# A change to a kernel

A Trainium2 kernel in Tile for eight cores. Each change is traced through the code before it is run; then its result is given, and at the end why.

## The inputs

From the reference program:

~~~python
D_MODEL = 1024
BATCH = 1
SEQ = 1024
DEPTH = 1
HEAD_DIM = 64
DIFF_HEADS = 4
DIFF_VDIM = 2 * HEAD_DIM
DIFF_QK_WIDTH = DIFF_HEADS * 2 * HEAD_DIM
DIFF_WIDTH = DIFF_HEADS * DIFF_VDIM
NA_HEADS = 8
NA_WIDTH = NA_HEADS * HEAD_DIM
MIX_WIDTH = DIFF_WIDTH + NA_WIDTH
IN_COLS = 2 * DIFF_QK_WIDTH + DIFF_WIDTH + 3 * NA_WIDTH
GRID_W = 64
NA_ROWS = 8
NA_COLS = 16
MEM_TOKENS = 256
MEM_HEADS = 4
MEM_HEAD_DIM = 64
MEM_WIDTH = MEM_HEADS * MEM_HEAD_DIM
N_EXPERTS = 32
TOP_K = 4
D_FF = 1024
SWIGLU_LIMIT = 7.0
SWIGLU_ALPHA = 1.702
Q_BLOCK = 128
MOE_BLOCK = 128
RMS_EPS = 1e-5
kernel_name = "hybrid_diffattn_natten_moe_encoder"
_drawn_inputs = setup_float32
def setup_float32(seed: int = 0) -> dict:
    key = jax.random.key(0)
    ks = jax.random.split(key, 24)
    L = DEPTH
    nrm = lambda k, shape, s: jax.random.normal(k, shape, jnp.float32) * s
    gain = lambda k, shape: 1.0 + nrm(k, shape, 0.05)
    return {
        "x": nrm(ks[0], (BATCH, SEQ, D_MODEL), 1.0),
        "mem": nrm(ks[1], (BATCH, MEM_TOKENS, D_MODEL), 1.0),
        "norm_mix_g": gain(ks[2], (L, D_MODEL)),
        "w_in": nrm(ks[3], (L, D_MODEL, IN_COLS), D_MODEL ** -0.5),
        "lambda_q1": nrm(ks[4], (L, HEAD_DIM), 0.1),
        "lambda_k1": nrm(ks[5], (L, HEAD_DIM), 0.1),
        "lambda_q2": nrm(ks[6], (L, HEAD_DIM), 0.1),
        "lambda_k2": nrm(ks[7], (L, HEAD_DIM), 0.1),
        "subln_g": gain(ks[8], (L, DIFF_VDIM)),
        "rpb": nrm(ks[9], (L, NA_HEADS, 2 * NA_ROWS - 1, 2 * NA_COLS - 1), 0.1),
        "w_out": nrm(ks[10], (L, MIX_WIDTH, D_MODEL), MIX_WIDTH ** -0.5),
        "norm_mem_q_g": gain(ks[11], (L, D_MODEL)),
        "norm_mem_kv_g": gain(ks[12], (L, D_MODEL)),
        "w_mq": nrm(ks[13], (L, D_MODEL, MEM_WIDTH), D_MODEL ** -0.5),
        "w_mkv": nrm(ks[14], (L, D_MODEL, 2 * MEM_WIDTH), D_MODEL ** -0.5),
        "w_mo": nrm(ks[15], (L, MEM_WIDTH, D_MODEL), MEM_WIDTH ** -0.5),
        "norm_ffn_g": gain(ks[16], (L, D_MODEL)),
        "w_router": nrm(ks[17], (L, D_MODEL, N_EXPERTS), D_MODEL ** -0.5),
        "b_router": nrm(ks[18], (L, N_EXPERTS), 0.01),
        "w1": nrm(ks[19], (L, N_EXPERTS, D_MODEL, 2 * D_FF), D_MODEL ** -0.5),
        "b1": nrm(ks[20], (L, N_EXPERTS, 2 * D_FF), 0.01),
        "w2": nrm(ks[21], (L, N_EXPERTS, D_FF, D_MODEL), D_FF ** -0.5),
        "b2": nrm(ks[22], (L, N_EXPERTS, D_MODEL), 0.01),
        "norm_final_g": gain(ks[23], (D_MODEL,)),
    }
def setup_float32(seed=0):
    import zlib
    import numpy as np
    out = dict(_drawn_inputs(seed))
    spreads = {}
    factors = {'norm_mem_q_g': 2.988,
     'norm_mem_kv_g': 2.774,
     'b1': 23.273,
     'b2': 26.735,
     'b_router': 3.725}
    for name, (base, spread) in spreads.items():
        noise = np.random.default_rng([zlib.crc32(name.encode()), seed]).standard_normal(out[name].shape)
        drawn = base * np.exp(spread * noise) if base else spread * noise
        out[name] = __import__('jax').numpy.asarray(drawn.astype(out[name].dtype))
    for name, factor in factors.items():
        out[name] = (out[name] * factor).astype(out[name].dtype)
    return out
def setup_inputs():
    return {k: jnp.asarray(v).astype(jnp.bfloat16) for k, v in setup_float32(0).items()}
~~~

## The kernel

This version passes the check below. Parts that the changes do not touch are left out, as marked.

~~~python
from contextlib import ExitStack
import numpy as np
import ml_dtypes
from concourse import mybir, bass
from concourse.libnrt import PhysicalAddress, get_dma_mask_from_physical, logical_to_physical_core_id
F32 = mybir.dt.float32
BF = mybir.dt.bfloat16
HF = mybir.dt.float16
U32 = mybir.dt.uint32
ALU = mybir.AluOpType
ACT = mybir.ActivationFunctionType
AX = mybir.AxisListType
PSUM = bass.MemoryType.PSUM
DRAM = bass.MemoryType.DRAM
NEG = -1e30
GROUPS = [list(range(8))]
CAP = 256
HUGE = 1e30
TINY = 1e-20
EPS = 1e-5
TAKEN, NOTHING = -(2.0 ** 127), -(2.0 ** 126)
ARMS = 128 if all(logical_to_physical_core_id(i, 0, trn_type="TRN2") == logical_to_physical_core_id(i, 1, trn_type="TRN2") for i in range(128)) else 512
ORDER = mybir.DependencyInfo(mybir.DependencyClass.NoSync, mybir.DependencyReason.DATA)
SYNC = mybir.DependencyInfo(mybir.DependencyClass.Sync, mybir.DependencyReason.DATA)
LN8 = -2.0794415416798357
def input_shard_spec():
    e = ("core_a", "core_b", "hbm")
    return {
        "w1": (None, e, None, None),
        "b1": (None, e, None),
        "w2": (None, e, None, None),
        "b2": (None, e, None),
        "rpb": (None, e, None, None),
    }
def _consts():
    bf = ml_dtypes.bfloat16
    p = np.arange(128)
    ident = np.eye(128)
    strict = (p[:, None] < p[None, :]).astype(np.float32)
    ones = np.ones((128, 128))
    iota = np.broadcast_to(np.arange(1, CAP + 1), (128, CAP))
    qc = p % 64
    cs = np.clip(qc - 8, 0, 48)
    kc = np.arange(64)
    colmask = np.where((kc[None] >= cs[:, None]) & (kc[None] < cs[:, None] + 16), 0.0, NEG)
    cb = np.concatenate([strict, ones, iota, colmask], 1).astype(bf)
    tv = np.zeros((128, 8, 4, 3))
    tv[..., 0] = p[:, None, None] + 128 * np.arange(8)[None, :, None]
    tv[..., 2] = 1
    tv = tv.reshape(128, 96).astype(np.float16)
    cf = np.concatenate([ident, np.broadcast_to(np.arange(32), (128, 32)), 1024 + p[:, None], 1152 + p[:, None]], 1)
    pos = np.arange(1024)
    hi, lo = (pos // 128) * 128, pos % 128
    one = np.ones(1024)
    qrow = np.stack([np.stack([hi, lo, one, one]), -np.stack([hi, lo, one, one])]).astype(np.float16)
    krow, tri = [], []
    for h in range(4):
        s = 2.0 ** (-2 * (h + 1))
        krow.append(s * np.stack([one, one, -hi, -lo]))
        tri.append(-2 * s * np.maximum(p[:, None] - p[None, :], 0))
    return ident.astype(bf), cb, tv, cf.astype(np.float32), qrow, np.stack(krow).astype(np.float16), np.stack(tri).astype(bf)
def kernel(tc, ins, outs):
    nc = tc.nc
    PE, DV, SC, GP, SY = nc.tensor, nc.vector, nc.scalar, nc.gpsimd, nc.sync
    id_np, cb_np, tv_np, cf_np, qrow_np, krow_np, tri_np = _consts()
    id_d, cb_d, tv_d, cf_d, qrow_d, krow_d, tri_d = [nc.inline_tensor(a, name=f"const{i}") for i, a in enumerate((id_np, cb_np, tv_np, cf_np, qrow_np, krow_np, tri_np))]
    pid = nc.partition_id()
    hd = pid // 2
    ds = bass.ds
    with ExitStack() as es:
        dram = es.enter_context(tc.tile_pool(name="dram", bufs=1, space=DRAM))
        per = es.enter_context(tc.sbuf_pool(name="per", bufs=1))
        wp = es.enter_context(tc.sbuf_pool(name="wp", bufs=2))
        ps = es.enter_context(tc.psum_pool(name="ps", bufs=2))
        def psS(name):
            return ps.tile([128, 1024], F32, name=name, tag="S", bufs=2)
        def psB(name):
            return ps.tile([128, 512], F32, name=name, tag="b", bufs=4)
        def psT(name, dt=HF):
            return ps.tile([128, 1024], dt, name=name, tag="b", bufs=4)
        def warm(n, after=None, rows=None):
            pw = psB("warm")
            for i in range(n):
                mm = PE.matmul(pw[:], ident[:], cb[:, 0:512] if rows is None else rows, start=True, stop=True, skip_group_check=True)
                if after is not None:
                    tc.add_manual_dep(mm.ins, after.ins.name, ORDER, reason="not earlier")
        ident = per.tile([128, 128], BF, name="ident")
        idh = per.tile([128, 128], HF, name="idh")
        cb = per.tile([128, cb_np.shape[1]], BF, name="cb")
        tvb = per.tile([128, 96], HF, name="tvb")
        cf = per.tile([128, cf_np.shape[1]], F32, name="cf")
        strict = cb[:, 0:128]
        ones = cb[:, 128:256]
        iota = cb[:, 256:256 + CAP]
        colmask = cb[:, 256 + CAP:320 + CAP]
        iota32 = cf[:, 128:160]
        kst = per.tile([128, 2], F32, name="kst")
        x2 = per.tile([128, 1024], F32, name="x2")
        cols = per.tile([128, 121], F32, name="cols")
        gt = per.tile([128, 8, 4], F32, name="gt")
        partial = [dram.tile([1024 + CAP, 512], BF, name=f"partial{i}") for i in range(2)]
        hf_all = dram.tile([1024, 1024], HF, name="hf_all")
        rpd = dram.tile([64 * 1920], BF, name="rpd")
        pa_es = ExitStack()
        pa = pa_es.enter_context(tc.sbuf_pool(name="pa", bufs=1, reuse_waits="tile"))
        P = pa.tile([128, 8, 1024], BF, name="P")
        rows = pa.tile([121, 128], BF, name="rows")
        xown = pa.tile([128, 1024], BF, name="xown")
        win = pa.tile([128, 8, 448], BF, name="win", tag="W")
        rps = pa.tile([64, 15, 31], BF, name="rps")
        qall = pa.tile([128, 3, 1024], HF, name="qall", tag="Q")
        kall = pa.tile([128, 2, 1024], HF, name="kall", tag="K")
        qU, qL, qn = qall[:, 0, :], qall[:, 1, :], qall[:, 2, :]
        kT, kn = kall[:, 0, :], kall[:, 1, :]
        tri = pa.tile([128, 128], BF, name="tri")
        xnT = pa.tile([128, 8, 8, 128], HF, name="xnT", tag="B")
        v2 = pa.tile([128, 8, 256], HF, name="v2")
        o_recv = pa.tile([128, 8, 192], HF, name="o_recv")
        cc_es = ExitStack()
        cc = cc_es.enter_context(tc.collective(replica_groups=GROUPS, shared_outs=[xnT[:], v2[:], o_recv[:]], sems=4))
        def vec(t, r0, name, n):
            SY.dma_start(out=t[r0:r0 + n, :], in_=ins[name][0, :].rearrange("(k p) -> k p", p=128))
        SY.dma_start(out=xown[:], in_=ins["x"][0, ds(pid * 128, 128), :])
        SY.dma_start(out=ident[:], in_=id_d[:, :])
        vec(rows, 96, "norm_mix_g", 8)
        SY.dma_start(out=rps[:].rearrange("p a b -> p (a b)"), in_=ins["rpb"][0, 0, :, :].rearrange("a b -> (a b)").partition_broadcast(64))
        wi = ins["w_in"][0, :, :].rearrange("(k p) c -> p k c", p=128)
        for c0, n, off in ((0, 64, pid * 64), (64, 64, pid * 64 + 1536), (128, 64, pid * 64 + 512), (192, 64, pid * 64 + 2048)):
            SY.dma_start(out=win[:, :, c0:c0 + n], in_=wi[:, :, ds(off, n)])
        SC.preload_act_table_set("natural_log_exp_and_others")
        GP.memset(kst[:, 0:1], EPS)
        GP.memset(kst[:, 1:2], LN8)
        DV.tensor_copy(idh[:], ident[:])
        for t_ in (qall, kall):
            GP.memset(t_[64:128, :, :], 0.0)
        def act_table(name, after):
            pre = SC.preload_act_table_set(name)
            tc.add_manual_dep(pre.ins, after.ins.name, SYNC, reason="the table is loaded here, not earlier")
        def rsqrt(pool, ss, name, w, bias=None):
            ln = pool.tile([128, w], F32, name=name + "l")
            rr = pool.tile([128, w], F32, name=name)
            SC.activation(ln[:], ss, ACT.Ln, bias=kst[:, 0:1])
            if bias is None:
                SC.activation(rr[:], ln[:], ACT.Exp, scale=-0.5)
            else:
                SC.activation(rr[:], ln[:], ACT.Exp, scale=-0.5, bias=bias)
            return rr
        def colrows(lo, hi, src_lo, name):
            pc = ps.tile([128, 128], BF, name=name, tag="b", bufs=4)
            PE.transpose(pc[:, 0:hi - lo], rows[lo:hi, :], ident[src_lo:src_lo + hi - lo, src_lo:src_lo + hi - lo])
            DV.tensor_copy(cols[:, lo:hi], pc[:, 0:hi - lo])
        colrows(96, 104, 96, "pc0")
        gmix = lambda d: cols[:, 96 + d:97 + d]
        gkv = lambda d: cols[:, 104 + d:105 + d]
        gmq = lambda d: cols[:, 112 + d:113 + d]
        scol = cols[:, 120:121]
        junk = pa.tile([128, 1024], BF, name="junk")
        xss = pa.tile([128, 1], F32, name="xss")
        SC.activation(junk[:], xown[:], ACT.Square, scale=1.0 / 32, accum_out=xss[:])
        xrr = rsqrt(pa, xss[:], "xrr", 1)
        xdg = pa.tile([128, 128], HF, name="xdg")
        DV.tensor_scalar(xdg[:], idh[:], xrr[:], None, ALU.mult)
        xs = pa.tile([128, 8, 128], HF, name="xs", tag="Pn", bufs=2)
        pts = [psB(f"pxs{b}") for b in range(2)]
        part = lambda d: pts[d // 2 % 2][:, 256 * (d // 4) + 128 * (d % 2):256 * (d // 4) + 128 * (d % 2) + 128]
        for d in range(8):
            mm = PE.matmul(part(d), xown[:, 128 * d:128 * d + 128], xdg[:], start=True, stop=True, skip_group_check=True)
        warm(11, mm, xown[:, 0:512])
        for d in range(8):
            if d // 2 % 2:
                xs_last = SC.activation(xs[:, d, :], part(d), ACT.Copy, scale=gmix(d))
            else:
                DV.tensor_scalar(xs[:, d, :], part(d), gmix(d), None, ALU.mult)
        for half, sem in ((slice(0, 4), cc.sems[0]), (slice(4, 8), cc.sems[3])):
            inc = cc.remote_dma_broadcast_einops(xnT[:, :, half, :].rearrange("p r d t -> p r (d t)"), xs[:, half, :].rearrange("p d t -> p (d t)"), remote_sem=sem, repeat="R p f -> S p R f")
            cc.wait_inc(sem, inc, acquire=[xnT[:, :, half, :]])
        def later(out, in_):
            d = SY.dma_start(out=out, in_=in_)
            tc.add_manual_dep(d.ins, xs_last.ins.name, SYNC, reason="the tokens go first")
        def vec_later(t, r0, name, n):
            later(t[r0:r0 + n, :], ins[name][0, :].rearrange("(k p) -> k p", p=128))
        later(win[:, :, 256:384], wi[:, :, ds(hd * 128 + 1024, 128)])
        later(win[:, :, 384:448], wi[:, :, ds(pid * 64 + 2560, 64)])
        later(cb[:], cb_d[:, :])
        later(qU[64:68, :], qrow_d[0, :, :])
        later(qL[64:68, :], qrow_d[1, :, :])
        later(kT[64:68, :], krow_d[ds(hd, 1), :, :].rearrange("o a b -> (o a) b"))
        later(tri[:], tri_d[ds(hd, 1), :, :].rearrange("o a b -> (o a) b"))
        later(rows[0:64, :], ins["b1"][0, :, :].rearrange("e (k p) -> (e k) p", p=128))
        later(rows[64:96, :], ins["b2"][0, :, :].rearrange("e (k p) -> (e k) p", p=128))
        vec_later(rows, 104, "norm_mem_kv_g", 8)
        vec_later(rows, 112, "norm_mem_q_g", 8)
        vec_later(rows, 120, "subln_g", 1)
        rp = pa.tile([64, 15, 128], BF, name="rp", tag="C")
        BB = pa.tile([128, 16, 64], BF, name="BB")
        BI = pa.tile([128, 10, 64], BF, name="BI")
        zt = pa.tile([128, 512], BF, name="zt")
        GP.memset(rp[:], 0.0)
        GP.memset(zt[:], 0.0)
        GP.memset(BB[:], 0.0)
        GP.tensor_copy(rp[:, :, 48:79], rps[:])
        SY.dma_start(out=rpd[:].rearrange("(q j) -> q j", q=64), in_=rp[:].rearrange("p a b -> p (a b)"))
        sk = rpd[63:63 + 64 * 1919].rearrange("(q j) -> q j", j=1919)
        for half in range(2):
            b = BB[64 * half:64 * half + 64]
            SY.dma_start(out=b[:, half:half + 14, :], in_=sk[:, 0:1792].rearrange("q (a c) -> q a c", c=128)[:, :, 0:64])
            SY.dma_start(out=b[:, half + 14, :], in_=sk[:, 1792:1856])
        wmq = pa.tile([128, 8, 256], BF, name="wmq")
        later(wmq[:], ins["w_mq"][0, :, :].rearrange("(k p) f -> p k f", p=128))
        wsh = pa.tile([128, 2, 1024], BF, name="wsh", tag="D")
        SY.dma_start(out=wsh[:, 0, :], in_=ins["w_out"][0, ds(pid * 128, 128), :])
        lmb = pa.tile([128, 4, 64], BF, name="lmb")
        for i, n in enumerate(("lambda_q1", "lambda_q2", "lambda_k1", "lambda_k2")):
            SY.dma_start(out=lmb[:, i, :], in_=ins[n][0, :].partition_broadcast(128))
        wkv = pa.tile([128, 8, 512], BF, name="wkv", tag="C")
        SY.dma_start(out=wkv[:], in_=ins["w_mkv"][0, :, :].rearrange("(k p) f -> p k f", p=128))
        mem = pa.tile([128, 2, 1024], BF, name="mem")
        SY.dma_start(out=mem[:], in_=ins["mem"][0, :, :].rearrange("(k p) f -> p k f", p=128))
        wr = pa.tile([128, 8, 32], BF, name="wr")
        SY.dma_start(out=wr[:], in_=ins["w_router"][0, :, :].rearrange("(k p) f -> p k f", p=128))
        brb = pa.tile([128, 32], BF, name="brb")
        lg = pa.tile([128, 36], F32, name="lg")
        lr = pa.tile([128, 36], F32, name="lr")
        top = pa.tile([128, 8], F32, name="top")
        DV.memset(lg[:, 32:36], NOTHING)
        SY.dma_start(out=brb[:], in_=ins["b_router"][0, :].partition_broadcast(128))
        SY.dma_start(out=cf[:], in_=cf_d[:, :])
        SY.dma_start(out=tvb[:], in_=tv_d[:, :])
        paced = []
        def pace(out, in_, after=None):
            d = SY.dma_start(out=out, in_=in_)
            if len(paced) >= 2:
                tc.add_manual_dep(d.ins, paced[-2].name, SYNC, reason="at most two weight loads in flight")
            if after is not None:
                tc.add_manual_dep(d.ins, after.ins.name, SYNC, reason="the exchange goes first")
            paced.append(d.ins)
        def w1load(e, w1, after=()):
            for c in range(8):
                pace(w1[:, c, :], ins["w1"][0, e, 128 * c:128 * (c + 1), :], after[c] if c < len(after) else None)
            return w1
        def w2load(e, w2, after=None):
            for c in range(4):
                pace(w2[:, 2 * c:2 * c + 2, :], ins["w2"][0, e, 256 * c:256 * (c + 1), :].rearrange("(k p) f -> p k f", p=128), after if c < 2 else None)
            return w2
        def zero(i, r):
            pace(partial[i][r:r + 512, :].rearrange("(a p) f -> p a f", p=128), zt[:].unsqueeze(1).to_broadcast([128, 4, 512]))
        W1, W2 = {}, {}
        W1[0] = w1load(0, wp.tile([128, 8, 2048], BF, name="w1_0", tag="w1", bufs=2))
        wout = pa.tile([128, 8, 1024], BF, name="wout", tag="B")
        for c in range(4):
            pace(wout[:, 2 * c:2 * c + 2, :], ins["w_out"][0, 256 * c:256 * c + 256, :].rearrange("(k p) f -> p k f", p=128))
        W1[1] = w1load(1, wp.tile([128, 8, 2048], BF, name="w1_1", tag="w1", bufs=2))
        gff = pa.tile([128, 1024], BF, name="gff")
        SY.dma_start(out=gff[:], in_=ins["norm_ffn_g"][0, :].partition_broadcast(128))
        wmo = pa.tile([128, 2, 1024], BF, name="wmo", tag="K")
        vd = pa.tile([128, 8, 129], HF, name="vd")
        vn = pa.tile([128, 8, 65], HF, name="vn")
        GP.memset(vd[:, :, 128], 1.0)
        GP.memset(vn[:, :, 64], 1.0)
        def na_bias(t):
            if t == 0:
                return BB, 7, 0, 4
            if t == 1:
                return BB, 5, 0, 4
            if t < 6:
                return BI, 0, t - 2, 5
            return (BB, 3, 4, 4) if t == 6 else (BB, 1, 4, 4)
        pkq = {}
        for k0 in (0, 4):
            for h in range(2):
                sl = slice(512 * h, 512 * h + 512)
                for n, c0 in (("k", 128), ("q", 0)):
                    if k0 == 0:
                        pkq[n, h] = psB(f"p{n}{h}")
                    for k in range(k0, k0 + 4):
                        PE.matmul(pkq[n, h][:], win[:, k, c0:c0 + 128], xnT[:, 4 * h:4 * h + 4, k, :], start=k == 0, stop=k == 7)
                if k0:
                    pk, pq = pkq["k", h], pkq["q", h]
                    DV.tensor_copy(kT[0:64, sl], pk[0:64, :])
                    last_kn = DV.tensor_copy(kn[0:64, sl], pk[64:128, :])
                    SC.activation(qU[0:64, sl], pq[0:64, :], ACT.Copy, scale=0.125)
                    SC.activation(qn[0:64, sl], pq[64:128, :], ACT.Copy, scale=0.125)
                    GP.tensor_copy(qL[0:64, sl], qU[0:64, sl])
        def values(t):
            pv = psB(f"pv{t}")
            for j in range(2):
                for k in range(8):
                    PE.matmul(pv[:, 256 * j:256 * j + 192], xnT[:, t + j, k, :], win[:, k, 256:448], start=k == 0, stop=k == 7, skip_group_check=True)
            pvv = pv[:].rearrange("p (j c) -> p j c", j=2)
            DV.tensor_copy(vd[:, t:t + 2, 0:128], pvv[:, :, 0:128])
            return DV.tensor_copy(vn[:, t:t + 2, 0:64], pvv[:, :, 128:192])
        def scores(kt):
            ks = slice(128 * kt, 128 * kt + 128)
            s_ = psS(f"st{kt}")
            for lo, hi, q in ((0, 128 * kt + 128, qU), (128 * kt + 128, 1024, qL)):
                for b0 in (0, 512):
                    a, z = max(lo, b0), min(hi, b0 + 512)
                    if a < z:
                        PE.matmul(s_[:, a:z], kT[:, ks], q[:, a:z], start=True, stop=True, skip_group_check=True)
                    if q is qU and a <= 128 * kt < z:
                        PE.matmul(s_[:, ks], tri[:], ident[:], start=False, stop=True, skip_group_check=True)
            SC.activation(P[:, kt, :], s_[:], ACT.Exp)
        for kt in range(8):
# ... lines 304 to 307 left out
        tc.add_manual_dep(bb.ins, last_v.ins.name, ORDER, reason="keys and values go first")
# ... lines 309 to 312 left out
        lpr = pa.tile([128, 2, 64], F32, name="lpr")
        lam = pa.tile([128, 4], F32, name="lam")
        lp = DV.tensor_tensor(lpr[:], lmb[:, 0:2, :], lmb[:, 2:4, :], ALU.mult)
        tc.add_manual_dep(lp.ins, last_v.ins.name, ORDER, reason="keys and values go first")
# ... lines 317 to 322 left out
        pc = ps.tile([128, 128], BF, name="pc2", tag="b", bufs=4)
        PE.transpose(pc[:, 0:25], rows[96:121, :], ident[96:121, 96:121])
        DV.tensor_copy(cols[:, 104:121], pc[:, 8:25])
        b1v = cols[:, 0:64].rearrange("p (e h f) -> p e h f", e=4, h=2)[:, :, 1, :]
# ... lines 327 to 331 left out
        for d in range(8):
            PE.transpose(pt[:, 128 * d:128 * d + 128], wsh[:, 0, 128 * d:128 * d + 128], ident[:])
        DV.tensor_copy(wsh[:, 1, :], pt[:])
        pv2 = psB("pv2")
        for k in range(8):
            PE.matmul(pv2[:, 0:256], wsh[:, 1, 128 * k:128 * k + 128], wmqg[:, k, :], start=k == 0, stop=k == 7)
        v2s = pa.tile([128, 256], HF, name="v2s")
# ... lines 339 to 341 left out
        xoT = pa.tile([128, 1024], BF, name="xoT")
        pt = psT("pxoT", BF)
        for d in range(8):
            PE.transpose(pt[:, 128 * d:128 * d + 128], xown[:, 128 * d:128 * d + 128], ident[:])
        DV.tensor_copy(xoT[:], pt[:])
        o_send = pa.tile([128, 8, 192], HF, name="o_send")
        rec = pa.tile([128, 16], F32, name="rec")
        def na_tile(t):
# ... lines 350 to 353 left out
            for j in range(nk):
                c = slice(128 * j, 128 * j + 128)
                PE.matmul(n_[:, c], kn[:, (k0 + j) * 128:(k0 + j + 1) * 128], qn[:, qs], start=True, stop=False, skip_group_check=True)
                PE.matmul(n_[:, c], bfl[:, s0 * 64 + 128 * j:s0 * 64 + 128 * j + 128], ident[:], start=False, stop=True, skip_group_check=True)
            Pn = pa.tile([128, 640], BF, name="Pn", tag="Pn", bufs=2)
            SC.activation(Pn[:, 0:nk * 128], n_[:, 0:nk * 128], ACT.Exp)
# ... lines 360 to 373 left out
        mjunk = pa.tile([128, 1024], BF, name="mjunk", tag="xs2")
        mss = pa.tile([128, 2], F32, name="mss")
        for m in range(2):
            st = DV.scalar_tensor_tensor(mjunk[:], mem[:, m, :], 1.0 / 1024, mem[:, m, :], ALU.mult, ALU.mult, accum_out=mss[:, m:m + 1])
            tc.add_manual_dep(st.ins, done[3].ins.name, ORDER, reason="the memory may come late")
        mr = rsqrt(pa, mss[:], "mr", 2)
        mdg = pa.tile([128, 2, 128], HF, name="mdg")
        for m in range(2):
            DV.tensor_scalar(mdg[:, m, :], idh[:], mr[:, m:m + 1], None, ALU.mult)
        okc = pa.tile([128, 4], F32, name="okc")
        okb = pa.tile([128, 1], BF, name="okb")
        oki = pa.tile([128, 1], U32, name="oki")
# ... lines 386 to 393 left out
        qx = pa.tile([128, 256], F32, name="qx")
        pqx = psB("pqx")
        for g in range(2):
            for k in range(8):
                PE.matmul(pqx[:, 128 * g:128 * g + 128], wmqg[:, k, 128 * g:128 * g + 128], xoT[:, 128 * k:128 * k + 128], start=k == 0, stop=k == 7, skip_group_check=True)
        SC.copy(qx[:], pqx[:, 0:256])
        memT = pa.tile([128, 8, 256], HF, name="memT", tag="W")
        for d in range(0, 8, 2):
            pt = psB(f"pmt{d}")
            for j in range(2):
                for m in range(2):
                    PE.matmul(pt[:, 256 * j + 128 * m:256 * j + 128 * m + 128], mem[:, m, 128 * (d + j):128 * (d + j) + 128], mdg[:, m, :], start=True, stop=True, skip_group_check=True)
            for j in range(2):
                SC.activation(memT[:, d + j, :], pt[:, 256 * j:256 * j + 256], ACT.Copy, scale=gkv(d + j))
        mkT = pa.tile([128, 2, 256], HF, name="mkT")
        mv = pa.tile([128, 2, 256], HF, name="mv")
# ... lines 410 to 420 left out
        with tc.If(okv < 128):
            sm = pa.tile([128, 4], F32, name="sm")
            PT = pa.tile([128, 8, 128], BF, name="PT", tag="xs2")
            def safe_rows(s_, n, v, w, dst):
# ... lines 425 to 428 left out
                for j in range(n):
                    PE.transpose(pt[:, 128 * j:128 * j + 128], junk[:, 128 * j:128 * j + 128], ident[:])
                DV.tensor_copy(PT[:, 0:n, :].rearrange("p a b -> p (a b)"), pt[:, 0:128 * n])
                po = psB("posafe")
# ... lines 433 to 436 left out
            for t in range(8):
                qs = slice(128 * t, 128 * t + 128)
                s_ = psS("ssafe")
                for kt in range(8):
                    ks = slice(128 * kt, 128 * kt + 128)
                    PE.matmul(s_[:, ks], (qU if kt >= t else qL)[:, qs], kT[:, ks], start=True, stop=kt != t, skip_group_check=True)
                    if kt == t:
                        PE.matmul(s_[:, ks], ident[:], tri[:], start=False, stop=True, skip_group_check=True)
                safe_rows(s_, 8, lambda j: vd[:, j, :], 128, o_send[:, t, 0:128])
                bt, s0, k0, nk = na_bias(t)
                bfl = bt[:].rearrange("p a b -> p (a b)")
                s_ = psS("nsafe")
                for j in range(nk):
                    c = slice(128 * j, 128 * j + 128)
                    PE.matmul(s_[:, c], qn[:, qs], kn[:, (k0 + j) * 128:(k0 + j + 1) * 128], start=True, stop=False, skip_group_check=True)
                    PE.matmul(s_[:, c], ident[:], bfl[:, s0 * 64 + 128 * j:s0 * 64 + 128 * j + 128], start=False, stop=True, skip_group_check=True)
                safe_rows(s_, nk, lambda j: vn[:, k0 + j, :], 64, o_send[:, t, 128:192])
        inc = cc.remote_dma_broadcast_einops(o_recv[:], o_send[:], remote_sem=cc.sems[2], rearrange="R p S c -> S p R c")
# ... lines 455 to 458 left out
        late = pa.tile([128, 4, 1024], HF, name="late", tag="C")
        mixT, Pm, PmT, hfT = [late[:, i, :] for i in range(4)]
        hfb = pa.tile([128, 1024], HF, name="hfb")[:]
        postq = pa.tile([128, 3, 4, 128], HF, name="postq")
        od, dgo = postq[:, 0, :, :], postq[:, 1, :, :]
        mna = postq[:, 2, :, :].rearrange("p a b -> p (a b)")
        oss = pa.tile([128, 4], F32, name="oss")
        orv = o_recv[:].rearrange("p (h c) f -> p h c f", c=2)
        GP.tensor_copy(mna.rearrange("p (h f) -> p h f", h=8), o_recv[:, :, 128:192])
        for h in range(4):
            first = DV.scalar_tensor_tensor(od[:, h, :], orv[:, h, 1, 0:128], nlam, orv[:, h, 0, 0:128], ALU.mult, ALU.add)
            SC.activation(junk[:, 0:128], od[:, h, :], ACT.Square, scale=128.0 ** -0.5, accum_out=oss[:, h:h + 1])
            if h == 0:
                pace(wmo[:, 0, :], ins["w_mo"][0, 0:128, :], first)
                pace(wmo[:, 1, :], ins["w_mo"][0, 128:256, :], first)
                W2[0] = w2load(0, wp.tile([128, 8, 1024], BF, name="w2_0", tag="w2", bufs=1))
# ... lines 475 to 480 left out
        for b in range(2):
            PE.matmul(px[:, 512 * b:512 * b + 512], ident[:], xown[:, 512 * b:512 * b + 512], start=True, stop=False, skip_group_check=True)
        warm(6)
        pnt = psB("pnt")
        for j in range(4):
            PE.matmul(pnt[:, 128 * j:128 * j + 128], mna[:, 128 * j:128 * j + 128], idh[:], start=True, stop=True, skip_group_check=True)
        SC.copy(mixT[:, 512:1024], pnt[:])
        pdt = psB("pdt")
        for h in range(4):
            PE.matmul(pdt[:, 128 * h:128 * h + 128], od[:, h, :], dgo[:, h, :], start=True, stop=True, skip_group_check=True)
        DV.tensor_scalar(mixT[:, 0:512], pdt[:], scol, None, ALU.mult)
        korder = (4, 5, 6, 7, 0, 1, 2, 3)
        pq = psB("pqm")
        for ks_ in (korder[:4], korder[4:]):
            for k in ks_:
                for g in range(2):
                    PE.matmul(pq[:, 128 * g:128 * g + 128], v2[:, k, 128 * g:128 * g + 128], mixT[:, 128 * k:128 * k + 128], start=(k == 4 and g == 0), stop=k == 3, skip_group_check=True)
            for b in range(2):
                for k in ks_:
                    PE.matmul(px[:, 512 * b:512 * b + 512], mixT[:, 128 * k:128 * k + 128], wout[:, k, 512 * b:512 * b + 512], start=False, stop=False, skip_group_check=True)
        qm = pa.tile([128, 2, 128], HF, name="qm")
        DV.tensor_tensor(qm[:].rearrange("p g t -> p (g t)"), pq[:, 0:256], qx[:], ALU.add)
        pS = psS("pS")
        for h in range(4):
            o = 64 * (h % 2)
            sl_ = (h % 2) * 2 + h // 2
            PE.matmul(pS[:, 256 * sl_:256 * sl_ + 256], qm[o:o + 64, h // 2, :], mkT[o:o + 64, h // 2, :], start=True, stop=True, skip_group_check=True)
        mx = pa.tile([128, 4], F32, name="mx")
        msum = pa.tile([128, 4], F32, name="msum")
        nb = pa.tile([128, 4], F32, name="nb")
        xs1 = pa.tile([128, 3], F32, name="xs1")
# ... lines 512 to 520 left out
        def transpose8(src, dst, name):
            for b, cp in enumerate((DV.tensor_copy, SC.copy)):
                pt = psT(f"{name}{b}")
                for d in range(4):
                    PE.transpose(pt[:, 128 * d:128 * d + 128], src[:, 512 * b + 128 * d:512 * b + 128 * d + 128], idh[:])
                cp(dst[:, 512 * b:512 * b + 512], pt[:, 0:512])
        transpose8(Pm, PmT, "pPmT")
        pom = psB("pom")
        for h in range(4):
# ... lines 530 to 532 left out
            for m in range(2):
                PE.matmul(pom[o:o + 64, 128 * g:128 * g + 128], mv[:, m, 64 * h:64 * h + 64], PmT[:, 256 * sl_ + 128 * m:256 * sl_ + 128 * m + 128], start=m == 0, stop=m == 1, skip_group_check=True)
        omT = pa.tile([128, 2, 128], HF, name="omT")
        DV.tensor_copy(omT[:].rearrange("p g t -> p (g t)"), pom[:, 0:256])
        for b in range(2):
            for k in range(2):
                PE.matmul(px[:, 512 * b:512 * b + 512], omT[:, k, :], wmo[:, k, 512 * b:512 * b + 512], start=False, stop=k == 1, skip_group_check=True)
        xg_ = pa.tile([128, 1024], F32, name="xg_")
        for b in range(2):
# ... lines 542 to 550 left out
        def tokens(b):
            c = slice(512 * b, 512 * b + 512)
            inc = cc.remote_dma_broadcast_einops(hf_all[:, c].rearrange("(r p) f -> r p f", p=128), hfb[:, c], remote_sem=cc.sems[2 * b], repeat="R p f -> S R p f")
            cc.wait_inc(cc.sems[2 * b], inc, acquire=[hf_all[:, c]])
# ... lines 555 to 560 left out
        nv = pa.tile([128, 3], F32, name="nv")
        ge = pa.tile([128, 32], F32, name="ge")
        gs = pa.tile([128, 8, 4], F32, name="gs")
# ... lines 564 to 577 left out
        tc.add_manual_dep(cx.ins, last_exp.ins.name, SYNC, reason="the router goes first")
# ... lines 579 to 583 left out
        mask = pm.tile([128, 32], BF, name="mask")
        gated = DV.tensor_scalar(mask[:], gtf, 0.0, None, ALU.is_gt)
        W2[1] = w2_1 = pm.tile([128, 8, 1024], BF, name="w2_1")
        W1[2] = w1_2 = pm.tile([128, 8, 2048], BF, name="w1_2")
        yT = [pm.tile([128, 8, CAP], BF, name=f"yT{i}") for i in range(2)]
        W2[2] = w2_2 = pm.tile([128, 8, 1024], BF, name="w2_2")
        tv = pm.tile([128, 8, 4, 3], HF, name="tv")
        DV.tensor_copy(tv[:].rearrange("p a b c -> p (a b c)"), tvb[:])
        DV.tensor_copy(tv[:].rearrange("p a b c -> p (a b) c")[:, :, 1], gtf)
        pp = psB("pp")
        PE.matmul(pp[:, 0:32], strict, mask[:], start=True, stop=False, skip_group_check=True)
        for d in range(1, 8):
            PE.matmul(pp[:, 4 * d:32], ones, mask[:, 0:32 - 4 * d], start=False, stop=d == 7, skip_group_check=True)
        pos = pm.tile([128, 32], F32, name="pos")
        DV.scalar_tensor_tensor(pos[:], pp[:, 0:32], 1.0, mask[:], ALU.add, ALU.mult)
# ... lines 599 to 601 left out
        most = pm.tile([128, 1], U32, name="most")
        DV.reduce_max(most[:], pn[:, 0:4], AX.X)
        cnt = pm.tile([128, 4], U32, name="cnt")
        DV.tensor_scalar(cnt[:], pn[:, 0:4], 1.0, float(CAP), ALU.max, ALU.min)
        gfin = pm.tile([128, 1024], BF, name="gfin")
        gact = [pm.tile([128, 8, CAP], BF, name=f"ga{i}") for i in range(2)]
        scr = [[pm.tile([128, CAP], BF, name=f"sc{i}{j}") for i in range(3)] for j in range(2)]
        for t_ in scr[0] + scr[1]:
            GP.memset(t_[:], 0.0)
        ST = CAP // 128
        OHs, xTs, infs, ixs, regs, xgs = {}, {}, {}, {}, {}, {}
        def sized(ap, reg):
            return ap if reg is None else ap.shape_from_register(reg)
        pcol = lambda e, t: pos[:, 4 * t + e:4 * t + e + 1]
        tcol = lambda e, t: tv[:, t, e, :]
        bias = {e: [cols[:, 16 * e:16 * e + 16], cols[:, 64 + 8 * e:72 + 8 * e]] for e in range(4)}
        def onehot(e, ts, pcol=pcol):
            if e not in OHs:
                OHs[e] = pm.tile([128, 8, CAP], BF, name=f"OH{e}", tag="OH", bufs=2)
            for t in ts:
                made = DV.tensor_scalar(OHs[e][:, t, :], iota, pcol(e, t), None, ALU.is_equal)
            return made
        def counts(e):
            regs[e] = []
            for eng in (PE, DV, SC):
                v = eng.value_load(cnt[0:1, e:e + 1], min_val=1, max_val=CAP)
                rg = eng.shape_register(e)
                eng.move_shape([rg], [[(1, v)]])
                regs[e].append(rg)
        def slots(e, tcol=tcol):
            OH = OHs[e]
            pi = psB(f"pi{e}")
            for t in range(8):
                for s in range(ST):
                    PE.matmul(pi[:, 4 * s:4 * s + 3], OH[:, t, 128 * s:128 * s + 128], tcol(e, t), start=t == 0 and s == 0, stop=t == 7, skip_group_check=True)
            inf = pm.tile([128, ST, 3], F32, name=f"inf{e}", tag="inf", bufs=4)
            fx = pm.tile([128, ST], F32, name=f"fx{e}", tag="fx", bufs=4)
            ix = pm.tile([128, ST], U32, name=f"ix{e}", tag="ix", bufs=4)
# ... lines 640 to 644 left out
            tx = pm.tile([128, ST], U32, name=f"tx{e}", tag="tx", bufs=4)
            DV.tensor_copy(tx[:], inf[:, :, 0])
            xgs[e] = []
            for s in range(ST):
                xg = pm.tile([128, 1024], HF, name=f"xg{e}{s}", tag=f"xg{s}{e == 4}", bufs=1 if e == 4 else 2)
# ... lines 650 to 652 left out
        def gather(e):
            xT = pm.tile([128, 8, CAP], BF, name=f"xT{e}", tag="xT", bufs=2)
            last_copy[0] = None
            for s, xg in enumerate(xgs[e]):
                cuts = (0, 4, 8) if e == 0 and s else (0, 8)
                for i, (lo, hi) in enumerate(zip(cuts, cuts[1:])):
                    pt = psT(f"pxT{e}{s}{i}")
                    for d in range(lo, hi):
                        PE.transpose(pt[:, 128 * (d - lo):128 * (d - lo) + 128], xg[:, 128 * d:128 * d + 128], idh[:])
                    c = (SC.copy if s % 2 and i == len(cuts) - 2 else DV.tensor_copy)(xT[:, lo:hi, 128 * s:128 * s + 128], pt[:, 0:128 * (hi - lo)].rearrange("p (d t) -> p d t", t=128))
                    last_copy[0] = last_copy[0] or c
            xTs[e] = xT
        def glu(ph, out, bg, bl, tmp, rD, rA):
            g_, s_, l_ = tmp
            DV.tensor_scalar(sized(g_[:], rD), sized(ph[:, 0:CAP], rD), bg, 7.0, ALU.add, ALU.min)
            SC.activation(sized(s_[:], rA), sized(g_[:], rA), ACT.Silu, scale=1.702)
            DV.tensor_scalar(sized(l_[:], rD), sized(ph[:, 256:256 + CAP], rD), bl, 8.0, ALU.add, ALU.min)
            DV.scalar_tensor_tensor(out, l_[:], -6.0, s_[:], ALU.max, ALU.mult)
        def stage1(e, fs=range(8)):
            w1, xT, act = W1[e], xTs[e], gact[e % 2]
            rP, rD, rA = regs[e]
            b1 = bias[e][0]
            for f in fs:
                ph = psB(f"ph{e}{f}")
                for half in range(2):
                    o = sized(ph[:, 256 * half:256 * half + CAP], rP)
                    for k in range(8):
                        PE.matmul(o, w1[:, k, 1024 * half + 128 * f:1024 * half + 128 * f + 128], sized(xT[:, k, :], rP), start=k == 0, stop=k == 7, skip_group_check=True)
                glu(ph, act[:, f, :], b1[:, f:f + 1], b1[:, 8 + f:9 + f], scr[f % 2], rD, rA)
        last_act, last_copy = [None], [None]
        scat = [[], []]
        def rows_out(e, hb, y, chain=True):
            inf, ix = infs[e], ixs[e]
            new = []
            for s in range(ST):
                pt = psT(f"pyr{e}{s}{hb}", BF)
                for d in range(4):
                    PE.transpose(pt[:, 128 * d:128 * d + 128], y[:, 4 * hb + d, 128 * s:128 * s + 128], ident[:])
                yr = pm.tile([128, 512], BF, name=f"yr{e}{s}{hb}", tag="yr", bufs=4)
                DV.tensor_scalar(yr[:], pt[:, 0:512], inf[:, s, 1:2], None, ALU.mult)
                sc = GP.indirect_dma_start(out=partial[hb][:, :], out_offset=bass.IndirectOffsetOnAxis(ap=ix[:, s:s + 1], axis=0), in_=yr[:], in_offset=None, compute_op=ALU.add)
                for same in new if chain else ():
                    tc.declare_no_dep(sc.ins, same.ins, reason="the slots of one expert are different tokens")
                for prev in scat[hb] if chain else ():
                    tc.add_manual_dep(sc.ins, prev.ins.name, SYNC, reason="the same token may be in both")
                new.append(sc)
            scat[hb] = new
        def stage2(e, after_half=lambda hb: None):
# ... lines 701 to 703 left out
            for hb in range(2):
                for d in range(4 * hb, 4 * hb + 4):
                    py = psB(f"py{e}{d}")
                    o = sized(py[:, 0:CAP], rP)
                    for k in range(8):
                        PE.matmul(o, w2[:, k, 128 * d:128 * d + 128], sized(act[:, k, :], rP), start=k == 0, stop=k == 7, skip_group_check=True)
                    last_act[0] = SC.activation(sized(y[:, d, :], rA), sized(py[:, 0:CAP], rA), ACT.Identity, bias=b2[:, d:d + 1], scale=1.0 / 1.702)
                rows_out(e, hb, y)
                after_half(hb)
# ... lines 713 to 717 left out
        with tc.If(mostv > CAP):
            NP = 1024 // CAP - 1
            posx = pm.tile([128, NP, 4, 8], F32, name="posx")
            for p in range(NP):
                DV.tensor_scalar(posx[:, p], pos[:].rearrange("p (t e) -> p e t", e=4), float(-CAP * (p + 1)), None, ALU.add)
            posf = posx[:].rearrange("p a e t -> p (a e t)")
            tvf = tv[:].rearrange("p t e c -> p t (e c)")
            px8 = pm.tile([128, 8], F32, name="px8")
            tvx = pm.tile([128, 8, 3], HF, name="tvx")
            bx = pm.tile([128, 24], F32, name="bx")
            bf = pm.tile([128, 3], F32, name="bf")
            W1[4], W2[4] = w1_2, w2_1
            with tc.For_i(0, 4 * NP) as i:
# ... lines 731 to 742 left out
                with tc.For_i(0, 8) as f:
# ... lines 744 to 746 left out
                    for half in range(2):
                        for k in range(8):
                            PE.matmul(ph[:, 256 * half:256 * half + CAP], w1[:, k, ds(f * 128 + 1024 * half, 128)], xT[:, k, :], start=k == 0, stop=k == 7, skip_group_check=True)
                    glu(ph, act[:, ds(f, 1), :].rearrange("p o t -> p (o t)"), bf[:, 0:1], bf[:, 1:2], scr[0], None, None)
                with tc.For_i(0, 8) as d:
                    DV.tensor_copy(bf[:, 2:3], bx[:, ds(d + 16, 1)])
                    py = psB("py4")
                    for k in range(8):
                        PE.matmul(py[:, 0:CAP], w2[:, k, ds(d * 128, 128)], act[:, k, :], start=k == 0, stop=k == 7, skip_group_check=True)
                    SC.activation(y[:, ds(d, 1), :].rearrange("p o t -> p (o t)"), py[:, 0:CAP], ACT.Identity, bias=bf[:, 2:3], scale=1.0 / 1.702)
                for hb in range(2):
                    rows_out(4, hb, y, chain=False)
# ... lines 759 to 764 left out
        cnt2 = pm.tile([128, 4], U32, name="cnt2")
        later = DV.tensor_copy(cnt2[:], cnt[:])
        tc.add_manual_dep(later.ins, last_copy[0].ins.name, SYNC, reason="no register loads ahead of the branch")
        cnt = cnt2
        counts(1)
        def front(e, nxt, mid=None):
            ahead = e + 2 if e + 2 < 4 else None
            for f in range(4):
                stage1(e, [f])
                if ahead is not None:
                    if f < 3:
                        onehot(ahead, range(3 * f, min(8, 3 * f + 3)))
                    else:
                        slots(ahead)
            if ahead is not None:
                counts(ahead)
            if mid is not None:
                stage2(mid)
            last = 7 if e else 6
            stage1(e, range(4, last))
            if nxt is not None:
                gather(nxt)
            stage1(e, range(last, 8))
        front(0, 1)
        W1[3] = w1load(3, wp.tile([128, 8, 2048], BF, name="w1_3", tag="w1", bufs=2))
        w2load(2, w2_2)
        front(1, 2, 0)
        W2[3] = w2load(3, wp.tile([128, 8, 1024], BF, name="w2_3", tag="w2", bufs=1))
        pace(gfin[:], ins["norm_final_g"][:].partition_broadcast(128))
        fin = wp.tile([128, 16416], BF, name="fin", tag="w1", bufs=2)
# ... lines 795 to 800 left out
        def send_half(b):
            before = len(nc.cur_bb.bb.instructions)
            inc = cc.remote_dma_broadcast_einops(rs[:, b], partial[b][0:1024, :].rearrange("(s p) f -> s p f", p=128), remote_sem=cc.sems[b], rearrange="R S p f -> S p R f")
            if b == 0:
                for x in nc.cur_bb.bb.instructions[before:]:
                    tc.add_manual_dep(x, scat[1][-1].ins.name, ORDER, reason="the last rows of half 1 go to their queue first")
            cc.wait_inc(cc.sems[b], inc, acquire=[rs[:, b]])
        def to_rank0(b, pay):
            for arm in tc.SwitchCoreId([mybir.EngineType.Pool], n=ARMS):
                rank = arm.logical % 8
                own = arm.logical - rank
                phys = [logical_to_physical_core_id(own + r, arm.node_id_4, trn_type="TRN2") for r in range(8)]
                masks = [get_dma_mask_from_physical(p, phys[0]) for p in phys]
                to = PhysicalAddress.from_phys(phys[0])
                cc.remote_dma(oin[b][:, rank, :], pay, remote_sem=cc.sems[2 + b], pid=to.pnc, routing_id=to.rid, dma_engine_mask=masks[rank])
                if rank == 0:
                    cc.wait_inc(cc.sems[2 + b], sum(bin(m).count("1") for m in masks), acquire=[oin[b]])
# ... lines 818 to 822 left out
        fj = pm.tile([128, 512], BF, name="fj")
        ss3 = pm.tile([128, 4], F32, name="ss3")
        pay = pm.tile([128, 8, 256], BF, name="pay", tag="OH" if CAP == 256 else "pay", bufs=2)
        pay = [pay[:].rearrange("p a b -> p (a b)")[:, 1024 * b:1024 * b + 512 + 2 * b] for b in range(2)]
        act_table("natural_log_exp_and_others", last_act[0])
        for c, (a, z) in enumerate(cuts):
            mm = PE.matmul(px[c][:, 0:z - a], cf[:, 0:128], x2[:, a:z], start=True, stop=False, skip_group_check=True)
            tc.add_manual_dep(mm.ins, last_act[0].ins.name, SYNC, reason="not ahead of the experts")
        warm(12, mm)
        for c, (a, z) in enumerate(cuts):
            b, o = a // 512, a % 512
            for r in range(8):
                mm = PE.matmul(px[c][:, 0:z - a], ident[:], rs[:, b, r, o:o + z - a], start=False, stop=r == 7, skip_group_check=True)
            if c == 0:
                warm(5, mm)
            SC.activation(fj[:, 0:z - a], px[c][:, 0:z - a], ACT.Square, scale=1.0 / 32, accum_out=ss3[:, c:c + 1])
            if c == 1:
# ... lines 840 to 846 left out
        with tc.If(pid == 0):
            fs = pm.tile([128, 8], F32, name="fs")
            DV.tensor_tensor(fs[:], oin[1][:, :, 512], oin[1][:, :, 513], ALU.add)
            r3 = rsqrt(pm, fs[:], "r3", 8)
            ob = wp.tile([128, 8, 1024], BF, name="ob", tag="w1", bufs=2)
            for r in range(8):
                for b in range(2):
                    if r == 0 and b == 0:
                        SC.activation(ob[:, r, 0:512], oin[b][:, r, 0:512], ACT.Copy, scale=r3[:, r:r + 1])
                    else:
                        DV.tensor_scalar(ob[:, r, 512 * b:512 * b + 512], oin[b][:, r, 0:512], r3[:, r:r + 1], None, ALU.mult)
                SY.dma_start(out=outs[0][0, 128 * r:128 * r + 128, :], in_=ob[:, r, :])
# ... lines 859 to 861 left out
~~~

## The check

Each version is built for the chip and then run in the instruction-level simulator with its race detector on. The run must end, and the outputs must be finite and agree with the reference within bounds. A version can fail by a data race, a semaphore race, a deadlock, NaN or inf, wrong values, a read of memory that it has not written, or a refusal by the build. The simulator fills memory that was never written with NaN and refuses most reads of bytes that still belong to an earlier tile. Tile gives a tile its slot at its first write; tiles of one tag take their slots in the order in which the code first writes them, while other ready work may be reordered; a deadlock over slots is found when the kernel is built.

## Change 1, to the kernel above

~~~diff
--- before.py
+++ after.py
@@ -14,7 +14,7 @@
 DRAM = bass.MemoryType.DRAM
 NEG = -1e30
 GROUPS = [list(range(8))]
-CAP = 256
+CAP = 128
 HUGE = 1e30
 TINY = 1e-20
 EPS = 1e-5
@@ -81,7 +81,7 @@
         def warm(n, after=None, rows=None):
             pw = psB("warm")
             for i in range(n):
-                mm = PE.matmul(pw[:], ident[:], cb[:, 0:512] if rows is None else rows, start=True, stop=True, skip_group_check=True)
+                mm = PE.matmul(pw[:, 0:448], ident[:], cb[:, 0:448], start=True, stop=True, skip_group_check=True)
                 if after is not None:
                     tc.add_manual_dep(mm.ins, after.ins.name, ORDER, reason="not earlier")
         ident = per.tile([128, 128], BF, name="ident")
~~~

### Trace

1. Hunks in order.
   - `CAP = 128`: alters `iota`, the width of `cb`, `partial` rows (1024+CAP), `ST`, `OH`, `xT`, `yT`, `gact`, `scr`, the clamp in `cnt`, `mostv > CAP`, `NP`, and the tag of `pay`.
   - `warm`: output becomes `pw[:, 0:448]`, moving operand becomes `cb[:, 0:448]` for every call. The parameter `rows` is no longer used.

2. Width of `cb`. `cb = np.concatenate([strict, ones, iota, colmask], 1)` gives 128+128+128+64 = 448 columns, where it was 576. The old slice 0:512 would run past the tile; 0:448 ends exactly at its end. `colmask = cb[:, 256 + CAP:320 + CAP]` is 384:448, which is in bounds. The matmul writes 448 fp32 = 1792 bytes, inside one 2 KiB bank. Shapes and operand types are legal.

3. Callers of `warm` in the printed code: `warm(11, mm, xown[:, 0:512])`, then `warm(6)`, `warm(12, mm)` and `warm(5, mm)`. The last three read `cb` in both versions. The first passed `rows`, so it read `xown`; now it reads `cb`. That is a moved read, so who writes `cb` before it?

4. Writes of `cb` in code order. The tile is made by `cb = per.tile([128, cb_np.shape[1]], BF, name="cb")`, which writes nothing. The DMAs before the first `warm` fill `xown`, `ident`, `rows` (96:104), `rps` and `win`; the memsets fill `kst`, `qall` and `kall`. None touches `cb`. The only printed write is `later(cb[:], cb_d[:, :])`, after the `xs` loop and the broadcasts.

5. Could Tile order the load in front of the read? Dependencies come from the access history in code order: the eleven reads come first and the DMA second, which is a write after a read. The DMA therefore waits for the matmuls. Moreover `later` adds a SYNC edge from `xs_last`, the ScalarE scaling of `xs`, which needs the `part(d)` matmuls. The warm matmuls carry only `tc.add_manual_dep(mm.ins, after.ins.name, ORDER, ...)` on the eighth of those matmuls. Nothing makes them wait for the constants, and a wait on the later load would be backwards.

6. First trip: i = 0, `ident` has landed, and the moving operand `cb[:, 0:448]` is an SBUF range that no instruction has written, under a tile whose first write lies ahead. Trip 5 and trip 10 read the same bytes. Does it matter that `pw` is thrown away? For the values yes: no printed line reads `pw`. But the read itself is of memory never written, holding the simulator's NaN, which the check names as a failure. It does not depend on timing. Since Tile gives a slot at the first write, `cb` may not even have an address at that point; either way the fault is this read.

7. The remaining effects of CAP. `ST = CAP // 128` is 1, so `gather` makes one pass with `s = 0`, cuts (0, 8): eight transposes fill 1024 fp16 columns, 2 KiB, one bank. In `slots`, `pi` uses columns 0:3 with start at t = 0 and s = 0. In `glu`, `ph[:, 0:128]` and `ph[:, 256:384]` stay apart. Part of `slots` is left out.

8. Are rows past 128 lost? 1024 tokens times 4 choices over 32 experts average 128 per expert, so some experts exceed the cap. `cnt` clamps at `float(CAP)` and `with tc.If(mostv > CAP)` runs `NP = 1024 // 128 - 1 = 7` further passes over positions shifted by 128 to 896, with 28 trips for four experts. Together they cover 1024 positions. The first lines of the loop body are left out, so their index arithmetic is not judged.

9. `partial` shrinks to 1152 rows. Constants `1024 + p` reach 1151, in range; `1152 + p` would be out of range if used, but with `ST` of 1 only one slot group exists, and the lines that use it are left out. `send_half` reads rows 0:1024, unaffected.

10. `pay` has 8 × 256 bf16 = 4 KiB. `OH` is now 2 KiB, and the conditional sends `pay` to its own tag, so nothing outgrows its tag. Most other buffers that depend on `CAP` shrink, so space is no suspicion.

11. Weighing: the CAP hunk holds together in the printed lines. The `warm` hunk drops the operand that kept the early call on loaded data. Reading `cb` before its only load is certain on every schedule and comes near the kernel's start, ahead of anything CAP could do. NaN on the way is the second reading of the same event; a refusal at build over the unplaced tile is a third. The forecast is a read of unwritten memory.

Verdict before the run: it reads memory that it has not written, or goes out of bounds (chance of passing: 4 in 100).

### Result

The version read memory that it had not written, or went out of bounds.

~~~text
concourse.bass_interp.WorkerFailure: Worker process crashed during simulation: 1 (exit code 1), 2 (exit code 1), 3 (exit code 1), 4 (exit code 1), 5 (exit code 1), 6 (exit code 1), 7 (exit code 1), 8 (exit code 1)
Worker 1 raised RuntimeError: Attempt to read data for sbuf tensor cb_114 (id: 8) accessed memory that's uninitialized
(The other workers' errors are in this exception's `raised`, and on stderr.)
~~~

## Trying a fix

Steps 3 to 6 found this fault. The message's `cb_114` is the `cb` tile, read uninitialized on worker 1: `warm(11, mm, xown[:, 0:512])` ignores `rows`. The repair must again feed that call loaded `xown`, cut to the new 448 columns; later calls keep `cb`.

~~~diff
--- before.py
+++ after.py
@@ -82,5 +82,5 @@
             pw = psB("warm")
             for i in range(n):
-                mm = PE.matmul(pw[:, 0:448], ident[:], cb[:, 0:448], start=True, stop=True, skip_group_check=True)
+                mm = PE.matmul(pw[:, 0:448], ident[:], cb[:, 0:448] if rows is None else rows[:, 0:448], start=True, stop=True, skip_group_check=True)
                 if after is not None:
                     tc.add_manual_dep(mm.ins, after.ins.name, ORDER, reason="not earlier")
~~~

The first call reads `xown`, already loaded and read by the preceding matmuls, while the later calls read all 448 columns of the loaded `cb`. Both operands match the output width. The main risk is what the early failure hid: left-out index or zeroing lines may assume two slot groups, and the overflow branch above 128 rows now probably runs, up to 28 trips. The printed lines consistently follow `CAP`, so a pass is somewhat likelier than not. Chance of passing: 64 in 100.

The patched version passed the check.

The pass confirms that the read of unwritten `cb` is gone and that the check met no second fault behind it; the patched version was not run on a chip. The patch cures the fault without adding a wait, and gives up only the constant operand in the first `warm` call; the 448-column width and `CAP = 128` stay. The forecast guessed at left-out index and zeroing lines. The pass does not show that the branch above 128 rows ran, since no count is printed.

## Why change 1 failed

The rule that decides is that a matmul's read of memory never written fails, even when its result is thrown away; it comes from the check. Before the change, `if rows is None else rows` protected the early call.

On a chip only discarded sums would be affected: no printed line reads `pw`, and the Trainium skill's PSUM page says that a `first_mm` matmul clears the bits and overwrites. So only the checker objects (not run).

The trace in hindsight. Steps 3 to 6 decided it and hold. The recount agrees: 448 columns, 1792 bytes, `NP` 7, 28 trips, 1152 rows, `pay` 4 KiB. Step 6 left open that `cb` "may not even have an address"; the message settles that the build placed it and the simulator refused the read. Steps 7 to 9 rested partly on left-out lines of `slots` and of the loop body; the patched version differs from the failing one only in `warm`, so `CAP = 128` passes the check on its inputs, which does not bear out the left-out lines of the loop if its branch did not run.

To carry over. When a change makes a helper ignore an operand argument, check for each caller that the default operand's first write stands earlier in the code than that call, even if the result is thrown away.
